# A change to a kernel

A Trainium2 kernel in Tile. Each change is traced through the code before it is run; then its result is given, and at the end why.

## The inputs

From the reference program:

~~~python
D_MODEL = 2048
BATCH = 1
SEQ = 256
DEPTH = 1
CHUNK = 64
N_HEADS_M = 4
HEAD_DIM_M = 256
D_M = N_HEADS_M * HEAD_DIM_M
N_HEADS_SB = 8
HEAD_DIM_SB = 128
D_SB = N_HEADS_SB * HEAD_DIM_SB
CONV_W = 4
D_FF = 5632
D_PLE = 256
Q_BLOCK = 128
ALPHA = (2.0 * DEPTH) ** 0.25
BETA = (8.0 * DEPTH) ** -0.25
LN_EPS = 1e-5
NEG_BIG = -1e30
F_BIAS_LO = 3.0
F_BIAS_HI = 6.0
IN_COLS = 4 * D_M + 2 * N_HEADS_M + 3 * D_SB + 2 * D_MODEL
kernel_name = "hybrid_mlstm_stickbreaking_macaron_deepnorm"
_drawn_inputs = setup_inputs
def setup_inputs(seed: int = 0) -> dict:
    key = jax.random.key(seed)
    ks = jax.random.split(key, 24)
    f32 = jnp.float32
    def nrm(k, shape, scale):
        return jax.random.normal(k, shape, f32) * scale
    col_scale = jnp.concatenate([
        jnp.ones((2 * D_M,), f32), jnp.full((D_M,), BETA, f32),
        jnp.ones((D_M + 2 * N_HEADS_M + 2 * D_SB,), f32), jnp.full((D_SB,), BETA, f32),
        jnp.ones((2 * D_MODEL,), f32)])
    f_bias = jnp.linspace(F_BIAS_LO, F_BIAS_HI, N_HEADS_M, dtype=f32)
    b_gates_m = jnp.concatenate([nrm(ks[5], (DEPTH, N_HEADS_M), 0.1),
                                 f_bias[None, :] + nrm(ks[6], (DEPTH, N_HEADS_M), 0.1)], axis=-1)
    return {
        "x": nrm(ks[0], (BATCH, SEQ, D_MODEL), 1.0),
        "p": nrm(ks[1], (DEPTH, BATCH, SEQ, D_PLE), 1.0),
        "ffn1_w1": nrm(ks[2], (DEPTH, D_MODEL, D_FF), D_MODEL ** -0.5),
        "ffn1_w3": nrm(ks[3], (DEPTH, D_MODEL, D_FF), D_MODEL ** -0.5),
        "ffn1_w2": nrm(ks[4], (DEPTH, D_FF, D_MODEL), BETA * D_FF ** -0.5),
        "ln1_g": 1.0 + nrm(ks[7], (DEPTH, D_MODEL), 0.02),
        "ln1_b": nrm(ks[8], (DEPTH, D_MODEL), 0.02),
        "w_in": nrm(ks[9], (DEPTH, D_MODEL, IN_COLS), D_MODEL ** -0.5) * col_scale,
        "b_gates_m": b_gates_m,
        "conv_m": nrm(ks[10], (DEPTH, CONV_W, 2 * D_M), CONV_W ** -0.5),
        "norm_m": 1.0 + nrm(ks[11], (DEPTH, D_M), 0.02),
        "w_up_m": nrm(ks[12], (DEPTH, D_M, D_MODEL), BETA * D_M ** -0.5),
        "w_up_sb": nrm(ks[13], (DEPTH, D_SB, D_MODEL), BETA * D_SB ** -0.5),
        "w_out": nrm(ks[14], (DEPTH, D_MODEL, D_MODEL), BETA * D_MODEL ** -0.5),
        "ln2_g": 1.0 + nrm(ks[15], (DEPTH, D_MODEL), 0.02),
        "ln2_b": nrm(ks[16], (DEPTH, D_MODEL), 0.02),
        "ffn2_w1": nrm(ks[17], (DEPTH, D_MODEL, D_FF), D_MODEL ** -0.5),
        "ffn2_w3": nrm(ks[18], (DEPTH, D_MODEL, D_FF), D_MODEL ** -0.5),
        "ffn2_w2": nrm(ks[19], (DEPTH, D_FF, D_MODEL), BETA * D_FF ** -0.5),
        "ln3_g": 1.0 + nrm(ks[20], (DEPTH, D_MODEL), 0.02),
        "ln3_b": nrm(ks[21], (DEPTH, D_MODEL), 0.02),
        "w_ple_gate": nrm(ks[22], (DEPTH, D_MODEL, D_MODEL), D_MODEL ** -0.5),
        "w_ple_proj": nrm(ks[23], (DEPTH, D_PLE, D_MODEL), D_PLE ** -0.5),
    }
def setup_inputs(seed=0):
    import zlib
    import numpy as np
    out = dict(_drawn_inputs(seed))
    spreads = {}
    factors = {'ln1_g': 3.088,
     'ln1_b': 2.885,
     'norm_m': 8.0,
     'ln2_g': 3.022,
     'ln2_b': 3.196,
     'ln3_g': 3.201,
     'ln3_b': 3.073}
    for name, (base, spread) in spreads.items():
        noise = np.random.default_rng([zlib.crc32(name.encode()), seed]).standard_normal(out[name].shape)
        drawn = base * np.exp(spread * noise) if base else spread * noise
        out[name] = jnp.asarray(drawn.astype(out[name].dtype))
    for name, factor in factors.items():
        out[name] = (out[name] * factor).astype(out[name].dtype)
    return out
~~~

## The kernel

This version passes the check below. Parts that the changes do not touch are left out, as marked.

~~~python
import heapq
from contextlib import ExitStack
import concourse.bass as bass
import concourse.tile as tile
from concourse import mybir
from concourse._compat import with_exitstack
F32 = mybir.dt.float32
F32R = mybir.dt.float32r
ACT = mybir.ActivationFunctionType
ALU = mybir.AluOpType
P = 128
S = 256
TT = S // P
D = 2048
FF = 5632
HM, DM = 4, 256
HS, DS = 8, 128
PLE = 256
ALPHA = 2.0 ** 0.25
EPS = 1e-5
COL = 512
PAGES = 44
TEMP_BUFS = 6
RAW_FFN, RAW_MIX, RAW_EDGE = 9, 5, 4
SPLIT_FFN, SPLIT_MIX, SPLIT_EDGE = 7, 6, 11
EDGE = 6
PSUM_BUFS = 8
SKEW = 6
WARM = 5
WARM2 = 2
TURN_GAP = 3.4
DELAY = {
    "after": 14.0, "form": 18.0, "ln_turn": 5.0, "ln_step": 1.7, "h": 8.0, "silu": 6.0, "late": 9.0, "rest": 1.2, "mt": 3.2,
    "sbt": 4.6, "g0": 3.0, "g1": 4.0, "g2": 12.0, "cv0": 1.0, "cv1": 3.5, "cv2": 1.3,
    "m0": 3.0, "m1": 0.6, "m2": 0.6, "m3": 4.6, "m4": 4.6, "s0": 6.6, "s1": 6.7, "s2": 5.0,
}
class Sched:
    def __init__(self):
        self.now = 0.0
        self.heap = []
        self.count = 0
        self.slots = []
    def spawn(self, gen, delay=0.0):
        self.count += 1
        heapq.heappush(self.heap, (self.now + delay, self.count, gen))
    def spaced(self, gen, delay, gap):
        due = self.now + delay
        for t in sorted(self.slots):
            if abs(t - due) < gap - 1e-9:
                due = t + gap
        self.slots = [t for t in self.slots if t > self.now - gap] + [due]
        self.spawn(gen, due - self.now)
    def step(self):
        due, _, gen = heapq.heappop(self.heap)
        try:
            delay = next(gen)
        except StopIteration:
            return
        self.count += 1
        heapq.heappush(self.heap, (max(due, self.now) + delay, self.count, gen))
    def run(self):
        while self.heap and self.heap[0][0] <= self.now + 1e-9:
            self.step()
    def until(self, ready):
        while not ready():
            assert self.heap, "nothing left to run"
            self.step()
class ActT:
    def __init__(self, alloc, forms=None):
        self.alloc = alloc
        self.forms, self.whole = forms, {}
        self.tiles = {}
        self.left = {}
    def get(self, c, tt):
        if (c, tt) not in self.tiles:
            self.tiles[c, tt] = self.alloc()
            self.left[c, tt] = 4
        return self.tiles[c, tt]
    def mark(self, c, tt, n):
        self.left[c, tt] -= n
    def ready(self, c, tt):
        return self.left.get((c, tt)) == 0
class Raw:
    def __init__(self, src, cols, plus=None):
        self.src, self.cols, self.plus, self.tile = src, cols, plus, None
class Weight:
    def __init__(self, raw, loads, frees, make=None, after=None):
        self.raw, self.loads, self.frees, self.make, self.after = raw, loads, frees, make, after
        self.cols, self.uses, self.index, self.made = raw.cols, 0, None, False
class Unit:
    def __init__(self, tile, tt, acc, act, chunk, sub, start, stop, done):
        self.tile, self.cols, self.tt, self.acc = tile, tile.cols, tt, acc
        self.act, self.chunk, self.sub = act, chunk, sub
        self.start, self.stop, self.done = start, stop, done
        tile.uses += 1
class Boundary:
    def __init__(self, mixer):
        self.mixer = mixer
def weave(main, side):
    n = sum(isinstance(u, Unit) for u in main)
    out, at, seen = [], 0, 0
    for u in main:
        out.append(u)
        if isinstance(u, Unit):
            seen += 1
            while at < len(side) and at * n < seen * len(side):
                out.append(side[at])
                at += 1
    return out
def flat(pairs):
    return [u for p in pairs for u in p]
def skewed(pairs):
    return [p[0] for p in pairs] + [p[1] for p in pairs]
@with_exitstack
def kernel_body(
    ctx: ExitStack,
    tc: tile.TileContext,
    x, p, ffn1_w1, ffn1_w3, ffn1_w2, ln1_g, ln1_b, w_in, b_gates_m, conv_m, norm_m,
    w_up_m, w_up_sb, w_out, ln2_g, ln2_b, ffn2_w1, ffn2_w3, ffn2_w2, ln3_g, ln3_b,
    w_ple_gate, w_ple_proj, out,
):
# ... lines 122 to 125 left out
    consts = ctx.enter_context(tc.tile_pool(name="consts", bufs=1))
    res_pool = ctx.enter_context(tc.tile_pool(name="res", bufs=1))
    page_pool = ctx.enter_context(tc.tile_pool(name="page", bufs=PAGES))
    temp_pool = ctx.enter_context(tc.tile_pool(name="temp", bufs=TEMP_BUFS))
    small = ctx.enter_context(tc.tile_pool(name="small", bufs=4))
    ps_pool = ctx.enter_context(tc.tile_pool(name="ps", bufs=PSUM_BUFS, space=bass.MemoryType.PSUM))
    ctx.enter_context(tc.manual_schedule())
    sched = Sched()
    temps = [0]
    def temp():
        sched.until(lambda: temps[0] < TEMP_BUFS)
        temps[0] += 1
        return temp_pool.tile([P, COL], F32, name="temp", tag="temp")
    def drop(n=1):
        temps[0] -= n
    def misc(shape):
        return ps_pool.tile(shape, F32, name="ms", tag="ps")
    def big(shape=(P, 1024)):
        return page_pool.tile(list(shape), F32, name="big", tag="page")
    def act_tile():
        return page_pool.tile([P, 2, 4, P], F32R, name="actT", tag="page")
    tables = {ACT.Silu: "silu_and_others", ACT.Sigmoid: "sigmoid_and_others", ACT.Sqrt: "sqrt_and_others",
              ACT.Exp: "natural_log_exp_and_others", ACT.Ln: "natural_log_exp_and_others"}
    table = [None]
    def use_table(func):
        if func in tables and tables[func] != table[0]:
            table[0] = tables[func]
            nc.scalar.preload_act_table_set(table[0])
    def activate(out, in_, func, **kw):
        use_table(func)
        nc.scalar.activation(out, in_, func, **kw)
    ones = consts.tile([P, P], F32, name="ones")
    nc.vector.memset(ones[:], 1.0)
    ident = consts.tile([P, P], F32, name="ident")
    nc.gpsimd.affine_select(ident[:], ones[:], pattern=[[-1, P]], compare_op=ALU.is_equal,
                            fill=0.0, base=0, channel_multiplier=1)
    eps = consts.tile([P, 1], F32, name="eps")
    nc.vector.memset(eps[:], EPS)
    xres = [res_pool.tile([P, D], F32, name=f"xres{t}") for t in range(TT)]
    def load_x(c, t):
        cs = slice(c * COL, (c + 1) * COL)
        nc.sync.dma_start(out=xres[t][:, cs], in_=x[t * P:(t + 1) * P, cs])
    tri = consts.tile([P, P], F32, name="tri")
    nc.gpsimd.affine_select(tri[:], ones[:], pattern=[[-1, P]], compare_op=ALU.is_ge,
                            fill=0.0, base=0, channel_multiplier=1)
    def split_psum(hi, lo, ps):
        nc.scalar.copy(hi, ps)
        nc.vector.tensor_tensor(out=lo, in0=ps, in1=hi, op=ALU.subtract)
    def transposed(src, act, c, t):
        ps = misc([P, 4, P])
        for k in range(4):
            nc.tensor.transpose(ps[:, k], src[:, k * P:(k + 1) * P], ident[:])
        dst = act.get(c, t)
        nc.scalar.copy(dst[:, 0], ps[:])
        if act.forms:
            if c not in act.whole:
                act.whole[c] = big()
            nc.scalar.copy(act.whole[c][:, t * COL:(t + 1) * COL], ps.rearrange("q k s -> q (k s)"))
        nc.vector.tensor_tensor(out=dst[:, 1], in0=ps[:], in1=dst[:, 0], op=ALU.subtract)
        act.mark(c, t, 4)
        if act.forms and all(act.ready(c, h) for h in range(TT)):
            sched.spawn(form_turn(act, c), DELAY["form"] + 5.0 * c)
    def form_turn(act, c):
        a = [act.whole[c][:, t * COL:(t + 1) * COL] for t in range(TT)]
        s12, s34 = temp(), temp()
        l, r = slice(0, 2 * P), slice(2 * P, 4 * P)
        nc.vector.tensor_tensor(out=s12[:, l], in0=a[1][:, r], in1=a[1][:, l], op=ALU.subtract)
        nc.vector.scalar_tensor_tensor(out=s12[:, r], in0=s12[:, l], scalar=-1.0, in1=a[0][:, l],
                                       op0=ALU.mult, op1=ALU.subtract)
        nc.vector.tensor_tensor(out=s34[:, l], in0=a[0][:, l], in1=a[1][:, l], op=ALU.subtract)
        nc.vector.tensor_tensor(out=s34[:, r], in0=a[0][:, r], in1=s12[:, r], op=ALU.add)
        yield 4.0
        for h, src in enumerate((s12, s34)):
            dst = act.forms.get(c, h)
            split_psum(dst[:, 0], dst[:, 1], src.rearrange("q (k s) -> q k s", s=P))
            drop()
            act.forms.mark(c, h, 4)
    def rows_of(w, r, col0, cols):
        return Raw(w[r:r + 2 * P, col0:col0 + cols].rearrange("(k p) c -> p k c", p=P), cols)
    def plain(raw):
        return Weight(raw, [raw], [raw])
    def group(w, rows, col0, cols, act, done):
        accs = [{} for _ in range(TT)]
        pairs = []
        for i, r in enumerate(rows):
            tile = plain(rows_of(w, r, col0, cols))
            pairs.append([Unit(tile, t, accs[t], act, r // COL, r % COL // P,
                               i == 0, i == len(rows) - 1, done) for t in range(TT)])
        return pairs
    def seven(wa, wb, rows, col0, cols, act, done):
        n = rows // (4 * P)
        accs = {m: {} for m in range(1, 8)}
        def unit(m, i, tile, src, half, sub):
            return Unit(tile, half, accs[m], src, i, sub, i == 0, i == n - 1, lambda ps, t, m=m: done(m, ps))
        def plus(out, a, b):
            def make():
                nc.vector.tensor_tensor(out=out.tile[:, :, :cols], in0=a.tile[:, :, :cols], in1=b.tile[:, :, :cols],
                                        op=ALU.add)
            return make
        units = []
        for m, sub in ((1, 0), (2, 2)):
            for i in range(n):
                units.append(unit(m, i, plain(rows_of(wa, (4 * i + sub) * P, col0, cols)), act, 0, sub))
        for i in range(n):
            b11, b12, b22, b21 = (rows_of(w, (4 * i + sub) * P, col0, cols)
                                  for w, sub in ((wa, 0), (wb, 0), (wb, 2), (wa, 2)))
            t1 = Raw(b12.src, cols, b11.src)
            t3, add = (Raw(b12.src, cols, b22.src), None) if i % 2 else (b12, plus(b12, b12, b22))
            first = Weight(t1, [t1], [])
            units += [
                unit(5, i, first, act.forms, 0, 0),
                unit(7, i, Weight(t3, [t3, b22], [t3], add), act.forms, 1, 0),
                unit(6, i, Weight(t1, [], [], plus(t1, t1, b22), first), act.forms, 0, 2),
                unit(4, i, Weight(b21, [b21], [t1, b21], plus(b21, t1, b21)), act, 1, 2),
                unit(3, i, Weight(b22, [], [b22]), act.forms, 1, 2),
            ]
        return units
    program = []
    def boundary(mixer):
        program.append(Boundary(mixer))
    class Norm:
        def __init__(self, g, b, act, after):
            self.g_in, self.b_in, self.act, self.after = g, b, act, after
            self.stats, self.half = {}, {}
        def load(self):
            use_table(ACT.Sqrt)
            self.g, self.b = [big(), big()], [big(), big()]
            for k in range(2):
                ks = slice(k * 1024, (k + 1) * 1024)
                nc.sync.dma_start(out=self.g[k][:], in_=self.g_in[ks].partition_broadcast(P))
                nc.sync.dma_start(out=self.b[k][:], in_=self.b_in[ks].partition_broadcast(P))
        def chunk(self, t, c):
            if t not in self.stats:
                self.stats[t] = small.tile([P, 4, 6], F32, name="stats", tag="stats")
            nc.vector.bn_stats(out=self.stats[t][:, c], in_=xres[t][:, c * COL:(c + 1) * COL])
            if c == 3:
                sched.spawn(self.finish(t))
        def finish(self, t):
            mv = small.tile([P, 2], F32, name="mv", tag="mv")
            nc.vector.bn_aggr(out=mv[:], in_=self.stats[t][:])
            rstd = small.tile([P, 1], F32, name="rstd", tag="rstd")
            activate(rstd[:], mv[:, 1:2], ACT.Sqrt, bias=eps[:, 0:1])
            nc.vector.reciprocal(out=rstd[:], in_=rstd[:])
            for c in range(4):
# ... lines 270 to 276 left out
                yield DELAY["ln_step"]
        def turn(self, t, c):
            xs = xres[t][:, c * COL:(c + 1) * COL]
            transposed(xs, self.act, c, t)
            if self.after:
                yield DELAY["after"]
                self.after(xs)
            return
            yield
    def scaled(xs):
        nc.gpsimd.tensor_scalar(out=xs, in0=xs, scalar1=ALPHA, scalar2=None, op0=ALU.mult)
    def ffn(w1, w3, w2, act, norm, skew=True, ahead=()):
        n = FF // COL
        hT = ActT(act_tile)
        def turn(src, c, t):
            transposed(src, hT, c, t)
            drop()
            return
            yield
        def up(c):
            s = {}
            def gate(ps, t):
                s[t] = temp()
                activate(s[t][:], ps, ACT.Silu)
            def hidden(ps, t):
                nc.vector.tensor_tensor(out=s[t][:], in0=ps, in1=s[t][:], op=ALU.mult)
                sched.spaced(turn(s[t], c, t), DELAY["h"] + 2.0 * t, TURN_GAP)
            return group(w1, range(0, D, 2 * P), c * COL, COL, act, gate), group(w3, range(0, D, 2 * P), c * COL, COL, act, hidden)
        def up7(c):
            r, held = {}, {}
            def both(out, a, b, op):
                nc.vector.tensor_tensor(out=out, in0=a, in1=b, op=op)
            def done(m, ps):
                held[m] = ps
                if m == 1:
                    r["u"] = temp()
                    nc.scalar.copy(r["u"][:], ps)
                elif m == 2:
                    r["g0"] = temp()
                    both(r["g0"][:], ps, r["u"][:], ALU.add)
                    sched.spawn(silu(r["g0"]), DELAY["silu"])
                elif m == 6:
                    u, v, z = r["u"], temp(), temp()
                    both(u[:], ps, u[:], ALU.add)
                    both(v[:], held[5], u[:], ALU.add)
                    r["v"], r["z"] = v, z
                    sched.spawn(rest(), DELAY["rest"])
                elif m == 4:
                    sched.until(lambda: "rest" in r)
                    both(r["u"][:], ps, r["u"][:], ALU.add)
                    sched.spawn(silu(r["u"]), DELAY["silu"])
                elif m == 3:
                    both(r["v"][:], ps, r["v"][:], ALU.subtract)
                    sched.spawn(late(r["u"], r["v"], r["z"], r["g0"]), DELAY["late"])
            def rest():
                both(r["u"][:], held[7], r["u"][:], ALU.add)
                both(r["z"][:], held[5], r["u"][:], ALU.add)
                r["rest"] = True
                return
                yield
            def silu(x):
                activate(x[:], x[:], ACT.Silu)
                return
                yield
            def late(u, v, z, g0):
                both(v[:], v[:], g0[:], ALU.mult)
                nc.vector.scalar_tensor_tensor(out=z[:], in0=z[:], scalar=-1.0, in1=u[:], op0=ALU.mult, op1=ALU.mult)
                drop(2)
                sched.spaced(turn(v, c, 0), DELAY["h"], TURN_GAP)
                sched.spaced(turn(z, c, 1), DELAY["h"] + 2.0, TURN_GAP)
                return
                yield
            return seven(w1, w3, D, c * COL, COL, act, done)
        def down(*chunks):
            pairs = []
            for g in range(D // COL):
                def add(ps, t, g=g):
                    xs = xres[t][:, g * COL:(g + 1) * COL]
                    nc.vector.scalar_tensor_tensor(out=xs, in0=ps, scalar=0.5, in1=xs,
                                                   op0=ALU.mult, op1=ALU.add)
                    if n - 1 in chunks:
                        norm.chunk(t, g)
                pairs += group(w2, [c * COL + r for c in chunks for r in (0, 2 * P)], g * COL, COL, hT, add)
            return pairs
        gate, hidden = zip(*(up(c) for c in (0, 3, 6, 9)))
        program.extend((skewed(gate[0][:SKEW]) if skew else flat(gate[0][:SKEW])) + flat(gate[0][SKEW:]))
        rest, tail = down(8, 9), down(10)
        main = flat(hidden[0] + gate[1] + down(0) + hidden[1] + down(1) + gate[2] + down(2, 3)
                    + hidden[2] + down(4) + gate[3] + down(5, 6) + hidden[3] + down(7) + rest[:8])
        program.extend(main[:8] + weave(main[8:], [u for c in (1, 2, 4, 5, 7, 8, 10) for u in up7(c)]))
        program.append(norm.load)
        program.extend(ahead)
        program.extend(flat(rest[8:]) + flat(tail[:-SKEW]) + skewed(tail[-SKEW:]))
        boundary(True)
    xT = ActT(act_tile, ActT(act_tile))
    def start(c, t):
        xs = xres[t][:, c * COL:(c + 1) * COL]
        transposed(xs, xT, c, t)
        scaled(xs)
        return
        yield
    x1T = ActT(act_tile)
    norm1 = Norm(ln1_g[0], ln1_b[0], x1T, None)
    ffn(ffn1_w1[0], ffn1_w3[0], ffn1_w2[0], xT, norm1, skew=False, ahead=[lambda: mixer_setup()])
    st = {}
    flags = set()
    def mixer_setup():
        st["sel"] = big()[0:HM, 0:HM * P].rearrange("q (h s) -> q h s", s=P)
        nc.vector.memset(st["sel"], 1.0)
        nc.gpsimd.affine_select(st["sel"], st["sel"], pattern=[[-1, HM], [0, P]], compare_op=ALU.is_equal,
                                fill=0.0, base=0, channel_multiplier=1)
        raw = temp()
        nc.sync.dma_start(out=raw[0:64, 0:P], in_=conv_m[0].rearrange("j (b q) -> (j b) q", q=P))
        st["cw"] = small.tile([P, 64], F32, name="cw", bufs=1)
        st["bi"] = small.tile([HM, 1], F32, name="bi", bufs=1)
        st["bf"] = small.tile([HM, 1], F32, name="bf", bufs=1)
# ... lines 393 to 395 left out
        def later():
            yield 4.0
            ps = misc([P, 64])
            nc.tensor.transpose(ps[:], raw[0:64, 0:P], ident[0:64, 0:64])
            nc.vector.tensor_copy(out=st["cw"][:], in_=ps[:])
            drop()
            flags.add("cw")
        sched.spawn(later())
    def wait(*names):
        while not all(f in flags for f in names):
            yield 0.6
    sq0 = 2 * DM * HM + 2 * DM * HM + 2 * HM
    def sb_columns(ps, t, first, count):
        for which in range(3):
            lo, hi = max(first, 8 * which), min(first + count, 8 * which + 8)
# ... lines 411 to 425 left out
        ps = misc([P, 4, P])
# ... lines 427 to 441 left out
    def gates_done(ps, t):
        stage_g[t] = small.tile([P, 2 * HM], F32, name="gst", tag="gst", bufs=2)
        nc.scalar.copy(stage_g[t][:], ps[:, 0:2 * HM])
        sb_columns(ps[:, 2 * HM:], t, 0, 2)
        if t == TT - 1:
            sched.spawn(gates(), DELAY["g0"])
    def gates():
        ps = misc([HM, 2, S])
# ... lines 450 to 458 left out
        activate(sp, sp, ACT.Exp, scale=-1.0)
        activate(sp, sp, ACT.Ln, bias=ones[0:HM, 0:1])
# ... lines 461 to 470 left out
        ps = misc([P, 2, TT, HM])
        for k, src in enumerate((ig, sp)):
            for t in range(TT):
                nc.tensor.transpose(ps[:, k, t], src[:, t * P:(t + 1) * P], ident[0:HM, 0:HM])
        st["a"] = small.tile([P, TT, HM], F32, name="aT", bufs=1)
        st["em"] = small.tile([P, TT, HM], F32, name="em", bufs=1)
# ... lines 477 to 479 left out
    def qk_done(which, g):
        stage = {}
        def done(ps, t):
            stage[t] = temp()
            nc.scalar.copy(stage[t][:], ps)
            if t == TT - 1:
                sched.spawn(conv(which, g, stage), DELAY["cv0"])
        return done
    def conv(which, g, stage):
        yield from wait("cw")
        for e in range(2):
# ... lines 491 to 496 left out
            if ("qk", h) not in st:
                st["qk", h] = page_pool.tile([P, 2, 2, S], F32, name="qk", tag="page")
# ... lines 499 to 513 left out
    def v_done(g):
        def done(ps, t):
            st["v", t, g] = big()[:, 0:2 * (DM + 1)].rearrange("q (h d) -> q h d", d=DM + 1)
            nc.vector.memset(st["v", t, g][:, :, DM:], 1.0)
            nc.scalar.copy(st["v", t, g][:, :, 0:DM], ps.rearrange("q (h d) -> q h d", d=DM))
            flags.add(("v", t, g))
        return done
    def load_norm_m():
        st["nm"] = big()
        nc.sync.dma_start(out=st["nm"][:], in_=norm_m[0].partition_broadcast(P))
    def mo_done(g):
        def done(ps, t):
            if ("mo", t) not in st:
                st["mo", t] = big()
            cs = slice(g * COL, (g + 1) * COL)
            activate(st["mo", t][:, cs], ps, ACT.Sigmoid)
            nc.gpsimd.tensor_tensor(out=st["mo", t][:, cs], in0=st["mo", t][:, cs],
                                    in1=st["nm"][:, cs], op=ALU.mult)
            flags.add(("mo", t, g))
        return done
    ymT, ysbT = ActT(act_tile), ActT(act_tile)
    def diag(tl):
        return tl[:, 0:512].rearrange("q (a s) -> q a s", s=S)[:, :, 0:P]
    def mlstm(h):
        yield from wait("gates", ("qk", 0, h), ("qk", 1, h), ("v", 0, h // 2), ("v", 1, h // 2))
        d = temp()
        ps = misc([P, S])
# ... lines 541 to 548 left out
        ps = misc([P, 3 * P])
# ... lines 550 to 556 left out
        mv = small.tile([P, TT, 2], F32, name="hmv", tag="hmv")
        r = small.tile([P, TT], F32, name="hr", tag="hr")
# ... lines 559 to 571 left out
        for t in range(TT):
            stats = small.tile([P, 6], F32, name="hst", tag="hst")
            nc.vector.bn_stats(out=stats[:], in_=hs[:, t])
            nc.vector.bn_aggr(out=mv[:, t], in_=stats[:])
        rstd = small.tile([P, TT, 1], F32, name="hrs", tag="hrs")
# ... lines 577 to 597 left out
        ps = misc([P, 3 * P])
# ... lines 599 to 611 left out
        ps = misc([P, 3 * P])
# ... lines 613 to 620 left out
        ps = misc([P, S])
# ... lines 622 to 629 left out
    def in_sequence(gens):
        for g in gens:
            yield from g
# ... lines 633 to 643 left out
    first = 2
# ... lines 645 to 653 left out
    gt = {}
    def gate_done(g, half):
        def done(ps, t):
            if (g, t) not in gt:
                gt[g, t] = big()
            activate(gt[g, t][:, half * COL:(half + 1) * COL], ps, ACT.Sigmoid)
        return done
    def up_done(g, half):
        def done(ps, t):
            a = gt[g, t][:, half * COL:(half + 1) * COL]
            nc.vector.tensor_tensor(out=a, in0=ps, in1=a, op=ALU.mult)
            if half:
                m = gt[g, t][:, 0:COL]
                nc.vector.tensor_tensor(out=m, in0=m, in1=a, op=ALU.add)
                if g == 3:
                    sched.spawn(merge_turn(g, t), DELAY["mt"])
        return done
    def merge_turn(g, t):
        transposed(gt[g, t], mergedT, g, t)
        return
        yield
    def branch(g, half):
        return flat(group(w_in, range(0, D, 2 * P), ga0 + half * D + g * COL, COL, x1T, gate_done(g, half)))
    def ups(g):
        return (flat(group(w_up_m, range(0, HM * DM, 2 * P), g * COL, COL, ymT, up_done(g, 0)))
                + flat(group(w_up_sb, range(0, HS * DS, 2 * P), g * COL, COL, ysbT, up_done(g, 1))))
# ... lines 680 to 687 left out
    def out_done(g):
        def done(ps, t):
            xs = xres[t][:, g * COL:(g + 1) * COL]
            nc.vector.scalar_tensor_tensor(out=xs, in0=xs, scalar=ALPHA, in1=ps, op0=ALU.mult, op1=ALU.add)
            norm2.chunk(t, g)
        return done
# ... lines 694 to 707 left out
    def load_p():
        for t in range(TT):
            raw = temp()
            nc.sync.dma_start(out=raw[:, 0:PLE], in_=p[t * P:(t + 1) * P])
            sched.spawn(turn_p(raw, t), 8.0)
    def turn_p(raw, t):
        ps = misc([P, 2, P])
        for k in range(2):
            nc.tensor.transpose(ps[:, k], raw[:, k * P:(k + 1) * P], ident[:])
        dst = pT.get(0, t)
        split_psum(dst[:, 0, 0:2], dst[:, 1, 0:2], ps[:])
        pT.mark(0, t, 4)
        drop()
        return
        yield
    def proj_done(g):
        def done(ps, t):
            if (g // 2, t) not in proj:
                proj[g // 2, t] = big()
            nc.scalar.copy(proj[g // 2, t][:, (g % 2) * COL:(g % 2 + 1) * COL], ps)
        return done
    def ple_done(c0, n):
        def done(ps, t):
            cs = slice(c0, c0 + n)
            y = temp()[:, :n]
            activate(y, ps, ACT.Sigmoid)
            nc.vector.tensor_tensor(out=y, in0=y, in1=proj[c0 // 1024, t][:, c0 % 1024:c0 % 1024 + n], op=ALU.mult)
            nc.vector.tensor_tensor(out=y, in0=y, in1=xres[t][:, cs], op=ALU.add)
            nc.sync.dma_start(out=out[t * P:(t + 1) * P, cs], in_=y)
            drop()
        return done
    at = len(program) - 24
    program.insert(at, load_p)
    for g in range(4):
        program.extend(flat(group(w_ple_proj[0], range(0, PLE, 2 * P), g * COL, COL, pT, proj_done(g))))
    for c0, n in ((0, COL), (512, COL), (1024, COL), (1536, 256), (1792, 256)):
        program.extend(flat(group(w_ple_gate[0], range(0, D, 2 * P), c0, n, x3T, ple_done(c0, n))))
    def warm(n):
        ps = misc([P, P])
        for _ in range(n):
            nc.tensor.matmul(ps[:], ones[:], ones[:], start=True, stop=True)
    warm(WARM)
    weights, edges = [], []
    for u in program:
        if isinstance(u, Boundary):
            edges.append((len(weights), u.mixer))
        elif isinstance(u, Unit) and u.tile.index is None:
            u.tile.index = len(weights)
            weights.append(u.tile)
    raws = [r for w in weights for r in w.loads]
    splits = {}
    pos = {"load": 0, "split": 0, "at": 0, "raw": 0}
    def limits(j):
        if any(-EDGE <= j - e < EDGE for e, _ in edges):
            return RAW_EDGE, SPLIT_EDGE
        mixer = [m for e, m in edges if e <= j][-1:] == [True]
        return (RAW_MIX, SPLIT_MIX) if mixer else (RAW_FFN, SPLIT_FFN)
    def pieces(j):
        return [slice(0, 1), slice(1, 2)] if j == 0 else [slice(0, 2)]
    def loads(most=len(raws)):
        while pos["load"] < most and pos["raw"] < (4 if pos["at"] < 6 else limits(pos["split"])[0]):
            j = pos["load"]
            r = raws[j]
            r.tile = page_pool.tile([P, 2, COL], F32, name="raw", tag="page")
            for ks in pieces(j):
                nc.sync.dma_start(out=r.tile[:, ks, :r.cols], in_=r.src[:, ks])
                if j == 0 and ks.start == 0:
                    load_x(0, 1)
            if r.plus is not None:
                nc.gpsimd.dma_start(out=r.tile[:, :, :r.cols], in_=r.plus, accum_op=ALU.add)
            pos["load"] += 1
            pos["raw"] += 1
    def make(j):
        if j >= len(weights):
            return
        w = weights[j]
        if w.after is not None and w.after.index >= pos["split"]:
            return
        if w.make and not w.made and all(r.tile is not None for r in w.loads):
            w.make()
            w.made = True
    def split_one():
        j = pos["split"]
        w = weights[j]
        make(j)
        assert w.made or not w.make
        r = w.raw.tile[:, :, :w.cols]
        splits[j] = [page_pool.tile([P, 2, COL], F32R, name="split", tag="page") for _ in range(2)]
        hi, lo = (h[:, :, :w.cols] for h in splits[j])
        for ks in pieces(j):
            nc.scalar.copy(hi[:, ks], r[:, ks])
            make(j + 1)
            if weights[min(j + 1, len(weights) - 1)].made or not weights[min(j + 1, len(weights) - 1)].make:
                make(j + 2)
            nc.vector.tensor_tensor(out=lo[:, ks], in0=r[:, ks], in1=hi[:, ks], op=ALU.subtract)
        pos["split"] += 1
        pos["raw"] -= len(w.frees)
        for r in w.frees:
            r.tile = None
        loads()
    def splits_due():
        most = pos["at"] + 3 if pos["at"] < 8 else len(weights)
        while pos["split"] < most and len(splits) < limits(pos["split"])[1]:
            split_one()
    for c in range(4):
# ... lines 813 to 815 left out
        for t in range(TT):
            if c:
                load_x(c, t)
            sched.spawn(start(c, t), max(0.01 * t, 5.2 * c + 1.3 * t - 2.6))
        loads(2 * c + 2)
    sched.run()
    split_one()
    sched.now = 0.02
# ... lines 824 to 826 left out
    for u in program:
        if isinstance(u, Boundary):
            continue
        if not isinstance(u, Unit):
            u()
            continue
        sched.until(lambda: u.act.ready(u.chunk, u.tt))
        j = u.tile.index
        pos["at"] = max(pos["at"], j)
        while pos["split"] <= j:
            split_one()
        if u.start:
            u.acc["ps"] = ps_pool.tile([P, COL], F32, name="mm", tag="ps")
        ps = u.acc["ps"][:, :u.cols]
        a, w = u.act.tiles[u.chunk, u.tt], splits[j]
        for k in range(2):
            hi, lo = a[:, 0, u.sub + k], a[:, 1, u.sub + k]
            first, last = u.start and k == 0, u.stop and k == 1
            nc.tensor.matmul(ps, hi, w[0][:, k, :u.cols], start=first, stop=False)
            nc.tensor.matmul(ps, hi, w[1][:, k, :u.cols], start=False, stop=False)
            nc.tensor.matmul(ps, lo, w[0][:, k, :u.cols], start=False, stop=last)
        sched.now += 6 * 0.2161 * u.cols / COL
        u.tile.uses -= 1
        if u.tile.uses == 0:
            splits.pop(j)
        if u.stop:
            u.done(ps, u.tt)
        sched.run()
        splits_due()
    assert not sched.heap and not temps[0]
_INS = ["x", "p", "ffn1_w1", "ffn1_w3", "ffn1_w2", "ln1_g", "ln1_b", "w_in", "b_gates_m", "conv_m", "norm_m",
        "w_up_m", "w_up_sb", "w_out", "ln2_g", "ln2_b", "ffn2_w1", "ffn2_w3", "ffn2_w2", "ln3_g", "ln3_b",
        "w_ple_gate", "w_ple_proj"]
_OUTS = [((1, S, D), "float32")]
def kernel(**inputs):
    import numpy as np
    import concourse.bacc as bacc
    from concourse.bass_utils import run_bass_kernel_spmd
    nc = bacc.Bacc("TRN2", target_bir_lowering=False, num_devices=1)
    arrays, args = {}, []
    for name in _INS:
        a = np.ascontiguousarray(inputs[name])
        arrays[f"in_{name}_dram"] = a
        args.append(nc.dram_tensor(f"in_{name}_dram", a.shape, mybir.dt.from_np(a.dtype), kind="ExternalInput").ap())
    for i, (shape, dtype) in enumerate(_OUTS):
        dt = mybir.dt.from_np(np.dtype(dtype))
        args.append(nc.dram_tensor(f"out_{i}_dram", shape, dt, kind="ExternalOutput").ap())
# ... lines 874 to 878 left out
~~~

## The check

Each version is built for the chip and then run in the instruction-level simulator with its race detector on. The run must end, and the outputs must be finite and agree with the reference within bounds. A version can fail by a data race, a semaphore race, a deadlock, NaN or inf, wrong values, a read of memory that it has not written, or a refusal by the build. The simulator fills memory that was never written with NaN and refuses most reads of bytes that still belong to an earlier tile. Tile gives a tile its slot at its first write; tiles of one tag take their slots in the order in which the code first writes them, while other ready work may be reordered; a deadlock over slots is found when the kernel is built.

## Change 1, to the kernel above

~~~diff
--- before.py
+++ after.py
@@ -21,7 +21,7 @@
 COL = 512
 PAGES = 44
 TEMP_BUFS = 6
-RAW_FFN, RAW_MIX, RAW_EDGE = 9, 5, 4
+RAW_FFN, RAW_MIX, RAW_EDGE = 12, 5, 4
 SPLIT_FFN, SPLIT_MIX, SPLIT_EDGE = 7, 6, 11
 EDGE = 6
 PSUM_BUFS = 8
@@ -87,6 +87,7 @@
     def __init__(self, raw, loads, frees, make=None, after=None):
         self.raw, self.loads, self.frees, self.make, self.after = raw, loads, frees, make, after
         self.cols, self.uses, self.index, self.made = raw.cols, 0, None, False
+        self.then = None
 class Unit:
     def __init__(self, tile, tt, acc, act, chunk, sub, start, stop, done):
         self.tile, self.cols, self.tt, self.acc = tile, tile.cols, tt, acc
@@ -104,7 +105,8 @@
         if isinstance(u, Unit):
             seen += 1
             while at < len(side) and at * n < seen * len(side):
-                out.append(side[at])
+                if side[at] is not None:
+                    out.append(side[at])
                 at += 1
     return out
 def flat(pairs):
@@ -189,11 +191,11 @@
         a = [act.whole[c][:, t * COL:(t + 1) * COL] for t in range(TT)]
         s12, s34 = temp(), temp()
         l, r = slice(0, 2 * P), slice(2 * P, 4 * P)
-        nc.vector.tensor_tensor(out=s12[:, l], in0=a[1][:, r], in1=a[1][:, l], op=ALU.subtract)
-        nc.vector.scalar_tensor_tensor(out=s12[:, r], in0=s12[:, l], scalar=-1.0, in1=a[0][:, l],
+        nc.vector.tensor_tensor(out=s12[:, l], in0=a[1][:, l], in1=a[1][:, r], op=ALU.subtract)
+        nc.vector.tensor_tensor(out=s12[:, r], in0=s12[:, l], in1=a[0][:, l], op=ALU.subtract)
+        nc.vector.tensor_tensor(out=s34[:, l], in0=a[0][:, l], in1=a[1][:, l], op=ALU.subtract)
+        nc.vector.scalar_tensor_tensor(out=s34[:, r], in0=a[0][:, r], scalar=-1.0, in1=s12[:, r],
                                        op0=ALU.mult, op1=ALU.subtract)
-        nc.vector.tensor_tensor(out=s34[:, l], in0=a[0][:, l], in1=a[1][:, l], op=ALU.subtract)
-        nc.vector.tensor_tensor(out=s34[:, r], in0=a[0][:, r], in1=s12[:, r], op=ALU.add)
         yield 4.0
         for h, src in enumerate((s12, s34)):
             dst = act.forms.get(c, h)
@@ -214,32 +216,38 @@
         return pairs
     def seven(wa, wb, rows, col0, cols, act, done):
         n = rows // (4 * P)
-        accs = {m: {} for m in range(1, 8)}
-        def unit(m, i, tile, src, half, sub):
-            return Unit(tile, half, accs[m], src, i, sub, i == 0, i == n - 1, lambda ps, t, m=m: done(m, ps))
-        def plus(out, a, b):
+        banks = {k: {} for k in "XEBW"}
+        def unit(m, i, tile, src, half, sub, bank, first):
+            return Unit(tile, half, banks[bank], src, i, sub, first and i == 0, i == n - 1,
+                        lambda ps, t, m=m: done(m, banks))
+        def quarter(w, i, sub):
+            return rows_of(w, (4 * i + sub) * P, col0, cols)
+        def grow(raw, src):
+            def load():
+                nc.gpsimd.dma_start(out=raw.tile[:, :, :cols], in_=src.src, accum_op=ALU.add)
+            return load
+        def plus(a, b):
             def make():
-                nc.vector.tensor_tensor(out=out.tile[:, :, :cols], in0=a.tile[:, :, :cols], in1=b.tile[:, :, :cols],
+                nc.vector.tensor_tensor(out=a.tile[:, :, :cols], in0=a.tile[:, :, :cols], in1=b.tile[:, :, :cols],
                                         op=ALU.add)
             return make
-        units = []
-        for m, sub in ((1, 0), (2, 2)):
-            for i in range(n):
-                units.append(unit(m, i, plain(rows_of(wa, (4 * i + sub) * P, col0, cols)), act, 0, sub))
+        one, five, six, two, four, rest = [], [], [], [], [], []
         for i in range(n):
-            b11, b12, b22, b21 = (rows_of(w, (4 * i + sub) * P, col0, cols)
-                                  for w, sub in ((wa, 0), (wb, 0), (wb, 2), (wa, 2)))
-            t1 = Raw(b12.src, cols, b11.src)
-            t3, add = (Raw(b12.src, cols, b22.src), None) if i % 2 else (b12, plus(b12, b12, b22))
-            first = Weight(t1, [t1], [])
-            units += [
-                unit(5, i, first, act.forms, 0, 0),
-                unit(7, i, Weight(t3, [t3, b22], [t3], add), act.forms, 1, 0),
-                unit(6, i, Weight(t1, [], [], plus(t1, t1, b22), first), act.forms, 0, 2),
-                unit(4, i, Weight(b21, [b21], [t1, b21], plus(b21, t1, b21)), act, 1, 2),
-                unit(3, i, Weight(b22, [], [b22]), act.forms, 1, 2),
-            ]
-        return units
+            t, b21 = quarter(wa, i, 0), quarter(wa, i, 2)
+            w1, w5, w6 = Weight(t, [t], []), Weight(t, [], []), Weight(t, [], [])
+            w1.then, w5.then = grow(t, quarter(wb, i, 0)), grow(t, quarter(wb, i, 2))
+            one.append(unit(1, i, w1, act, 0, 0, "X", True))
+            five.append(unit(5, i, w5, act.forms, 0, 0, "E", True))
+            six.append(unit(6, i, w6, act.forms, 0, 2, "B", False))
+            two.append(unit(2, i, Weight(b21, [b21], []), act, 0, 2, "X", False))
+            four.append(unit(4, i, Weight(t, [], [t, b21], plus(t, b21)), act, 1, 2, "E", False))
+            b12, b22 = quarter(wb, i, 0), quarter(wb, i, 2)
+            rest.append(unit(7, i, Weight(b12, [b12, b22], [b12], plus(b12, b22)), act.forms, 1, 0, "W", False))
+            rest.append(unit(3, i, Weight(b22, [], [b22]), act.forms, 1, 2, "B", False))
+        lead = two[:1]
+        for i in range(n):
+            lead += two[i + 1:i + 2] + four[i:i + 1]
+        return one + five + [None, None] + six + lead + rest
     program = []
     def boundary(mixer):
         program.append(Boundary(mixer))
@@ -303,47 +311,42 @@
                 sched.spaced(turn(s[t], c, t), DELAY["h"] + 2.0 * t, TURN_GAP)
             return group(w1, range(0, D, 2 * P), c * COL, COL, act, gate), group(w3, range(0, D, 2 * P), c * COL, COL, act, hidden)
         def up7(c):
-            r, held = {}, {}
+            s = {}
             def both(out, a, b, op):
                 nc.vector.tensor_tensor(out=out, in0=a, in1=b, op=op)
-            def done(m, ps):
-                held[m] = ps
-                if m == 1:
-                    r["u"] = temp()
-                    nc.scalar.copy(r["u"][:], ps)
+            def done(m, banks):
+                ps = {k: v["ps"][:] for k, v in banks.items() if v}
+                if m == 5:
+                    e = temp()
+                    nc.scalar.copy(e[:], ps["E"])
+                    banks["B"]["ps"] = ps_pool.tile([P, COL], F32, name="mm", tag="ps")
+                    both(banks["B"]["ps"][:], ps["X"], e[:], ALU.subtract)
+                    drop()
+                elif m == 6:
+                    banks["W"]["ps"] = ps_pool.tile([P, COL], F32, name="mm", tag="ps")
+                    nc.scalar.copy(banks["W"]["ps"][:], ps["B"])
+                elif m == 4:
+                    s[1] = temp()
+                    nc.scalar.copy(s[1][:], ps["E"])
                 elif m == 2:
-                    r["g0"] = temp()
-                    both(r["g0"][:], ps, r["u"][:], ALU.add)
-                    sched.spawn(silu(r["g0"]), DELAY["silu"])
-                elif m == 6:
-                    u, v, z = r["u"], temp(), temp()
-                    both(u[:], ps, u[:], ALU.add)
-                    both(v[:], held[5], u[:], ALU.add)
-                    r["v"], r["z"] = v, z
-                    sched.spawn(rest(), DELAY["rest"])
-                elif m == 4:
-                    sched.until(lambda: "rest" in r)
-                    both(r["u"][:], ps, r["u"][:], ALU.add)
-                    sched.spawn(silu(r["u"]), DELAY["silu"])
+                    s[0] = temp()
+                    sched.spawn(silu(s[0], ps["X"]), DELAY["silu"])
+                elif m == 7:
+                    both(s[1][:], ps["W"], s[1][:], ALU.add)
+                    sched.spawn(silu(s[1], s[1][:]), DELAY["silu"])
                 elif m == 3:
-                    both(r["v"][:], ps, r["v"][:], ALU.subtract)
-                    sched.spawn(late(r["u"], r["v"], r["z"], r["g0"]), DELAY["late"])
-            def rest():
-                both(r["u"][:], held[7], r["u"][:], ALU.add)
-                both(r["z"][:], held[5], r["u"][:], ALU.add)
-                r["rest"] = True
+                    nc.vector.scalar_tensor_tensor(out=s[0][:], in0=ps["B"], scalar=-1.0, in1=s[0][:],
+                                                   op0=ALU.mult, op1=ALU.mult)
+                    sched.spaced(turn(s[0], c, 0), DELAY["h"], TURN_GAP)
+                    sched.spawn(late(ps["W"]), DELAY["late"])
+            def silu(out, src):
+                activate(out[:], src, ACT.Silu)
                 return
                 yield
-            def silu(x):
-                activate(x[:], x[:], ACT.Silu)
-                return
-                yield
-            def late(u, v, z, g0):
-                both(v[:], v[:], g0[:], ALU.mult)
-                nc.vector.scalar_tensor_tensor(out=z[:], in0=z[:], scalar=-1.0, in1=u[:], op0=ALU.mult, op1=ALU.mult)
-                drop(2)
-                sched.spaced(turn(v, c, 0), DELAY["h"], TURN_GAP)
-                sched.spaced(turn(z, c, 1), DELAY["h"] + 2.0, TURN_GAP)
+            def late(w):
+                nc.vector.scalar_tensor_tensor(out=s[1][:], in0=w, scalar=-1.0, in1=s[1][:],
+                                               op0=ALU.mult, op1=ALU.mult)
+                sched.spaced(turn(s[1], c, 1), DELAY["h"], TURN_GAP)
                 return
                 yield
             return seven(w1, w3, D, c * COL, COL, act, done)
@@ -358,15 +361,14 @@
                         norm.chunk(t, g)
                 pairs += group(w2, [c * COL + r for c in chunks for r in (0, 2 * P)], g * COL, COL, hT, add)
             return pairs
-        gate, hidden = zip(*(up(c) for c in (0, 3, 6, 9)))
+        gate, hidden = zip(*(up(c) for c in (0, 5)))
         program.extend((skewed(gate[0][:SKEW]) if skew else flat(gate[0][:SKEW])) + flat(gate[0][SKEW:]))
-        rest, tail = down(8, 9), down(10)
-        main = flat(hidden[0] + gate[1] + down(0) + hidden[1] + down(1) + gate[2] + down(2, 3)
-                    + hidden[2] + down(4) + gate[3] + down(5, 6) + hidden[3] + down(7) + rest[:8])
-        program.extend(main[:8] + weave(main[8:], [u for c in (1, 2, 4, 5, 7, 8, 10) for u in up7(c)]))
+        rest, tail = down(9), down(10)
+        main = flat(hidden[0] + down(0) + down(1) + gate[1] + down(2) + hidden[1] + down(3, 4) + down(5, 6) + down(7, 8))
+        program.extend(main[:8] + weave(main[8:], [u for c in (1, 2, 3, 4, 6, 7, 8, 9, 10) for u in up7(c)]))
         program.append(norm.load)
         program.extend(ahead)
-        program.extend(flat(rest[8:]) + flat(tail[:-SKEW]) + skewed(tail[-SKEW:]))
+        program.extend(flat(rest) + flat(tail[:-SKEW]) + skewed(tail[-SKEW:]))
         boundary(True)
     xT = ActT(act_tile, ActT(act_tile))
     def start(c, t):
@@ -800,6 +802,8 @@
             if weights[min(j + 1, len(weights) - 1)].made or not weights[min(j + 1, len(weights) - 1)].make:
                 make(j + 2)
             nc.vector.tensor_tensor(out=lo[:, ks], in0=r[:, ks], in1=hi[:, ks], op=ALU.subtract)
+        if w.then:
+            w.then()
         pos["split"] += 1
         pos["raw"] -= len(w.frees)
         for r in w.frees:
~~~

### Trace

1. The hunks in order.
- `RAW_FFN` goes from 9 to 12: more raw tiles of tag "page" in flight.
- `Weight.then` is added. `weave` skips `None` entries.
- `form_turn`: new signs in `s12`, `s34`.
- `seven`: four accumulators X, E, B, W replace seven. One raw tile `t` grows by accumulating GpSimd DMAs. The unit order is new.
- `up7.done`: B and W are PSUM tiles of tag "ps" written by VectorE and ScalarE, then targeted by matmuls with `start=False`.
- `ffn`: chunks 0 and 5 are plain, nine chunks use `up7`, and the `down` order is new.
- `split_one` calls `w.then()` after the split.

2. Forms. With a0, a1 the token halves and l, r the row quarters: A11=a0l, A12=a0r, A21=a1l, A22=a1r. B11, B21 come from w1 and B12, B22 from w3. `s12[l]`=A21−A22, `s12[r]`=A21−A22−A11, `s34[l]`=A11−A21, `s34[r]`=−A12−`s12[r]`.

3. Is the algebra right if every seed is accumulated onto?
- X = A11·B11 + A12·B21, the gate of half 0.
- m5 = (A21−A22)(B11+B12) goes into E.
- B = X(m1) − m5 + m6, with m6 = (A21−A22−A11)(B11+B12+B22).
- Expanding gives W0 = −A11·B12 + (A21−A22−A11)B22.
- m3 adds (−A12−s12r)B22, so B = −(A11·B12 + A12·B22). The scalar −1.0 gives the hidden value of half 0.
- m7 = (A11−A21)(B12+B22), so W = −A21·B12 − A22·B22, again negated.
- m4 = A22(B11+B12+B22+B21). E+W = A21·B11 + A21·B12 + A22·B22 + A22·B21 − A21·B12 − A22·B22 = A21·B11 + A22·B21, the gate of half 1.

The identities hold on paper.

4. Growth of `t`. n = 2048/512 = 4, and the unit order is one(0..3), five(0..3), six(0..3), two0, two1, four0, two2, four1, two3, four2, four3, then 7, 3 four times. The split of w1 reads `t`, then `grow` adds B12. The split of w5 reads, then `grow` adds B22. Tile tracks the write after the reads and the later reads after the DMA. `plus(t, b21)` for four(i) is issued by `make(j)` or ahead by `make(j + 1)` or `make(j + 2)`. For four0 the earliest call is in the split of two0, as j+2. There `b21` of i=0 is loaded and w6 of every i is already split, so `t` is not altered early. For four1, the call comes at the split of four0 at the earliest. `b21` is only read by `plus`. This closes. The accumulate on `nc.gpsimd` is the legal queue.

5. Raw budget. Four `t` and four `b21` tiles stay until four(i) frees them, 8 in all. `b12` and `b22` add two per i. `loads()` fills to 12 in order. Woven main weights free themselves at their split, so 12 leaves 4 for lookahead. The second `ffn` call starts near a boundary, where `RAW_EDGE` is 4. The first 8 gate tiles come before any `up7` unit, which is past `EDGE`=6. At the end, `rest` and `tail` give 16 tiles before the boundary. Pages: raw 12, split 7×2=14, xT 8, forms 8, `whole` 4 (freed after the forms) and hT. That is 42 before hT. The old sum was 39 before hT against 44. The counts are Python limits, and Tile frees a raw tile after its last read, so later loads wait for slots. A slot deadlock over "page" is possible. With four `t` tiles pinned it cannot be settled by hand.

6. PSUM slots. X is live from one0 until the delayed `silu`, E until m4, B until m3 and W until `late`. That is 4 banks. The main stream holds 2 accumulators and `transposed` takes 1, so 7. At the hand-over W of chunk c waits 9.0 in `late` while X and E of chunk c+1 open, so 3 side banks. Eight slots suffice in count, and the old code held up to five in its interleaved part.

7. Is `s[0]` written before m3 reads it? `silu(s[0], X)` is spawned at two3 with delay 6.0. m3 completes after four2, four3 and 8 more side units, at least 10×1.297 = 13 time units later. `silu(s[1])` comes at m7+6.0 and `late` at m3+9.0, in that order. X receives m2 after `both(B, X, e)` is issued, since six lies between. Each `temp()` has its drop: `e` at once, `s[0]` and `s[1]` in `turn`.

8. Operand legality. `both(B, ps["X"], e)` has one PSUM tensor input and an fp32 PSUM output, which is allowed. `nc.scalar.copy(W, B)` goes PSUM to PSUM across two live tiles, so two banks, in fp32. It reads B after the `stop` of `six` and before m3 continues the sum, and the Trainium skill, "PSUM — Partial Sum Buffer", allows a synchronised read of a partial sum. The last flag does not clear bits on the chip. Whether the builder objects is not shown.

9. Do the seeds survive? `six` has `first` False and `7` has `first` False, so `u.start` is false and all their matmuls carry `start=False` into a freshly allotted tile. The same skill page states that VectorE and ScalarE writes neither set nor clear the written-bits. A later flagless matmul adds where the bit is set and overwrites where it is clear, and only a seed of 0 is safe either way. The bits are therefore those of the bank's previous user.
- After an "mm" tile, a full [128, 512] write sets all 512 columns on four quadrants, and the seed is added to.
- After a `misc([P, 4, P])` tile, four transposes each write 128 columns. If each clears the bank as a first matmul, only the last 128 columns stay set. m6 or m7 then overwrites the seed on columns 0 to 383.
- After `warm`, only columns 0 to 127 are set.

All these tiles share tag "ps" and the 8 slots, and no line steers B or W away from a bank last used by transposes.

10. How often? There are 18 seeded tiles per `ffn` call, 36 if the left-out second call is like the first. Per chunk period the pool sees about 4 side tiles, 2 transpose tiles, and 88/11 = 8 `down` tiles or fewer, so roughly one allocation in six or seven is a transpose tile. The chance that all 36 seeds land behind a full matmul is small. A lost seed removes m1−m5 from B, or W0 from W, on three quarters of a 512-column chunk of the hidden values. The result is finite and of order one in error before `w2`. No unwritten bytes are read, because the engines wrote the whole tile first.

11. `down` order. `down(c)` waits on hT through `sched.until(ready)`. The main part has 16+8+8+16+8+16+16+16+16 = 120 units, 112 woven against 9×30 = 270 side entries, or 12.4 main units per chunk. `down(1)` starts at woven unit 16, after chunk 1 ends at 12.4. `down(2)` starts at 40. `down(3,4)` starts at 64, after 49.8. `down(5,6)` starts at 80, after 62. `down(7,8)` starts at 96, after 87. Each producer comes first.

12. Weighing. The algebra, ordering and operand rules close. A page-slot deadlock or a builder refusal of flagless matmuls would be met first, but the printed lines establish neither. The seeded banks depend on inherited written-bits, which the simulator follows, and many seeds are exposed to banks left by transposes. The forecast is finite but wrong values, with a pass possible if slot rotation or the transposes leave the bits set.

Verdict before the run: it gives wrong values (chance of passing: 22 in 100).

### Result

The version deadlocked.

~~~text
DeadlockException: Deadlock detected!
Tile split_3451 (needed by I-3453, InstTensorTensor from kernel.py::804) is waiting for a slot of tag 'page' of pool 'page' (bufs=44); all of that tag's slots are held by actT_113, actT_132, actT_171, actT_188, actT_2271, actT_234, actT_2354, actT_257, actT_2833, actT_291, actT_2913, actT_2976, actT_3015, actT_314, actT_3394, actT_424, actT_427, actT_499, actT_502, actT_602, actT_605, actT_636, actT_639, raw_3083, raw_3095, raw_3115, raw_3142, raw_3202, raw_3214, raw_3232, raw_3244, raw_3296, raw_3351, raw_3402, raw_3436, split_3398, split_3399, split_3411, split_3412, split_3422, split_3423,  [cut]
If the tiles on a line above must be live at the same time, raise bufs= for their tag or give some of them another tag.
  line 878, in kernel: with tile.TileContext(nc) as tc:
~~~

## Trying a fix

Tile split_3451, the low half of a split, needs one of 44 "page" slots. The printed holders are 23 actT, 12 raw and 6 split tiles; three are cut off. The actT tiles fit xT 8, forms 8 and hT 7. `RAW_FFN` permits 12 raws and `SPLIT_FFN` 7 pairs, so 16 + 12 + 14 leaves two pages for hT.

`down(3, 4)` is 32 units, not the 16 of step 11: four column groups, four row blocks, two halves. It starts at woven unit 88 and keeps chunks 3 and 4 to 119; chunk 5 arrives near 91 and chunk 6 near 105 to 108. hT reaches 8, again with chunks 5 to 8. The change raised the raws and this peak together. One repair keeps raws plus splits within 20 pages: 9 and 5 pairs make 19.

~~~diff
--- before.py
+++ after.py
@@ -22,6 +22,6 @@
 PAGES = 44
 TEMP_BUFS = 6
-RAW_FFN, RAW_MIX, RAW_EDGE = 12, 5, 4
-SPLIT_FFN, SPLIT_MIX, SPLIT_EDGE = 7, 6, 11
+RAW_FFN, RAW_MIX, RAW_EDGE = 9, 5, 4
+SPLIT_FFN, SPLIT_MIX, SPLIT_EDGE = 5, 6, 11
 EDGE = 6
 PSUM_BUFS = 8
~~~

The peak becomes 16 + 8 + 9 + 10 = 43 of 44. `lead` pins at most six raws (four `t`, two `b21`), and a main raw makes seven, so nine still lets every split find its tile. Nine is also what the edge transitions held before. The seeded banks B and W remain: flagless matmuls after a transpose may overwrite their seeds, a second fault the deadlock hid, and it weighs heavily. Chance of passing: 36 in 100.

The patched version stopped with an error in the simulator.

~~~text
RuntimeError: I-659: start=False matmul into mm_634 outside an open accumulation group in that PSUM bank (none started, already stopped, or the data belongs to another group): missing start=True?
~~~

### A second try, on top of the first

The deadlock over "page" is gone; a fault that it hid now shows, near step 9's seeds. I-659 is a matmul with `start=False` into mm_634, a bank with no open accumulation group. B and W are such banks: `done` fills them from VectorE and ScalarE, and the units of `six` and 7 then go on without a start. The same slip sits in X and E: `one` and `five` stop their groups at `i == n - 1`, and `two` and `four` continue them with `start=False`; B is stopped by `six` before m3.

As these matmuls are written, each continuation needs, for the simulator's check, a group opened by TensorE. An identity matmul with `start=True` can put a copy of the sum there, which also settles the written-bits. `done` at m5 and m6 is the one place where all four handovers meet.

~~~diff
--- before.py
+++ after.py
@@ -317,13 +317,23 @@
             def done(m, banks):
                 ps = {k: v["ps"][:] for k, v in banks.items() if v}
+                def seed(k, src):
+                    if "ps" not in banks[k]:
+                        banks[k]["ps"] = ps_pool.tile([P, COL], F32, name="mm", tag="ps")
+                    nc.tensor.matmul(banks[k]["ps"][:], ident[:], src[:], start=True, stop=False)
                 if m == 5:
-                    e = temp()
+                    g, e = temp(), temp()
+                    nc.vector.tensor_copy(out=g[:], in_=ps["X"])
                     nc.scalar.copy(e[:], ps["E"])
-                    banks["B"]["ps"] = ps_pool.tile([P, COL], F32, name="mm", tag="ps")
-                    both(banks["B"]["ps"][:], ps["X"], e[:], ALU.subtract)
+                    seed("X", g)
+                    seed("E", e)
+                    both(g[:], g[:], e[:], ALU.subtract)
+                    seed("B", g)
+                    drop(2)
+                elif m == 6:
+                    b = temp()
+                    nc.scalar.copy(b[:], ps["B"])
+                    seed("B", b)
+                    seed("W", b)
                     drop()
-                elif m == 6:
-                    banks["W"]["ps"] = ps_pool.tile([P, COL], F32, name="mm", tag="ps")
-                    nc.scalar.copy(banks["W"]["ps"][:], ps["B"])
                 elif m == 4:
                     s[1] = temp()
~~~

Every sum is now read after its group has stopped, and each later matmul follows a `start=True` in its own bank; the last unit of each product supplies the stop. The algebra is unchanged. At m5 two temps join at most two of a waiting gate and two that pending turns release: six of six. PSUM tiles are as many as before. Risks left are the float32 seeds beside F32R products and any later page or slot fault, so a pass is somewhat likelier than not. Chance of passing: 66 in 100.

The patched version passed the check.

The run confirms that the patched lines pass in the simulator, not on a chip; the first try's run had already cleared the "page" deadlock. The patch cures both faults: the page demand falls, and each continued sum gets a group opened by TensorE. It gives up the raised `RAW_FFN` and part of the split lookahead. The seeds of X, E, B and W were not tested apart. Single `down` chunks instead of `down(3, 4)` might also cut pages.

One clause of the first try is false: by the printed delays, chunks 5 to 8 hold at most seven hT pages, because the last unit of `down(5, 6)` that reads chunk 5 comes before the second half of chunk 8 is transposed. The peak of 8 with chunks 3 to 6 stands. These counts are for the first `ffn` call; the second is among the left-out lines.

## Why change 1 failed

Tiles of one pool tag that must be live at the same time must fit its `bufs`, and `loads()` and `splits_due` fill their limits without looking at hT. Before the change `RAW_FFN` 9 left five pages for hT instead of two, with another `down` order.

The second rule is the simulator's: a matmul with `start=False`, written as these are, needs an open accumulation group in its bank. Before, each of the seven products had its own start and stop, and VectorE joined the sums in temps. For B and W the Trainium skill, "PSUM — Partial Sum Buffer", gives the ground: engine writes leave the written-bits alone, so a seed other than 0 is added to or overwritten as the bank's last user left them. For X and E the stop clears no bits on a chip, so there the objection is the checker's. The new seeds of X and E, and the second seed of B at m6, therefore only satisfy the checker.

On a chip. The build stops while the instructions are being ordered, so no program exists and nothing reaches a chip.

The trace in hindsight. Step 5 reached "42 before hT" and closed with "it cannot be settled by hand", never counting hT, although two slots remained. Its "8 in all" for pinned raws is also false: `lead` runs four0 before two2, so at most six are pinned.

Step 11 miscounted: a `down` of one chunk has 4 groups of 2 weight tiles for 2 token halves, 16 units and not 8. The main part has 192 units, 184 of them woven, or 20.4 per side chunk. Its unit positions are false, though its conclusion that producers come first holds. On the corrected scale eight hT pages are live at once: 42 + 8 = 50 against 44. Step 12 ranked a run-time fault above this build-time one, and its "the printed lines establish neither" is false for the pages, whose limits and unit order are printed.

Step 8 saw the flagless matmuls after a stop, and step 9 the seeded banks. The first try's run refused such a matmul in the simulator, after the build, so the wrong values that step 12 forecast were not seen.

To carry over. When a change raises a prefetch limit or delays the consumers of tiles that share one pool tag, add up, at each point of the new order, the tiles of every kind under that tag that later code still uses, and compare the largest sum with `bufs`. A sum above `bufs` at one point points to a build-time deadlock if those tiles must be live at the same time, and a deadlock there comes before any fault in values. When a change continues a PSUM sum, also check that a matmul opened a group in that bank and that the group has not yet been stopped.
